# A change to a kernel

A Trainium2 kernel in raw Bass. Each change is traced through the code before it is run; then its result is given, and at the end why.

## The inputs

From the reference program:

~~~python
D_MODEL = 1024
BATCH = 1
SEQ = 512
DEPTH = 1
CHUNK = 64
CONV_WIDTH = 512
CONV_KERNEL = 31
RWKV_WIDTH = 512
RWKV_HEAD = 64
RWKV_HEADS = RWKV_WIDTH // RWKV_HEAD
LORA_W = 64
LORA_A = 64
LORA_G = 128
N_EXPERTS = 64
TOP_K = 8
N_GROUPS = 8
TOPK_GROUPS = 4
D_EXPERT = 256
D_SHARED = 256
ROUTED_SCALE = 2.5
EXPERT_BLOCK = 256
RMS_EPS = 1e-6
LN_EPS = 1e-5
GN_EPS = 64e-5
COL_CONV = 2 * CONV_WIDTH
COL_RWKV = 3 * RWKV_WIDTH + LORA_W + LORA_A + LORA_G
COL_GATE = 2 * D_MODEL
D_IN = COL_CONV + COL_RWKV + COL_GATE
kernel_name = 'hybrid_conv_rwkv7_moe_stream_encoder'
_drawn_inputs = setup_inputs
def setup_inputs(seed: int = 0) -> dict:
    key = jax.random.key(seed)
    keys = jax.random.split(key, 40)
    counter = [0]
    def nk():
        k = keys[counter[0]]
        counter[0] += 1
        return k
    def nrm(shape, scale):
        return jax.random.normal(nk(), shape, jnp.float32) * scale
    def gain(shape):
        return 1.0 + nrm(shape, 0.05)
    L, D, CW, RW = DEPTH, D_MODEL, CONV_WIDTH, RWKV_WIDTH
    return {
        'x': nrm((BATCH, SEQ, D), 1.0),
        'c': nrm((BATCH, D), 1.0),
        'w_ada': nrm((L, D, 6 * D), 0.5 * D ** -0.5),
        'b_ada': nrm((L, 6 * D), 0.02),
        'norm_mix_pre': gain((L, D)),
        'norm_mix_post': gain((L, D)),
        'norm_ffn_pre': gain((L, D)),
        'norm_ffn_post': gain((L, D)),
        'w_in': nrm((L, D, D_IN), D ** -0.5),
        'mu_shift': jax.random.uniform(nk(), (L, COL_RWKV), jnp.float32),
        'conv_w': nrm((L, CONV_KERNEL, CW), CONV_KERNEL ** -0.5),
        'conv_b': nrm((L, CW), 0.02),
        'conv_ln_g': gain((L, CW)),
        'conv_ln_b': nrm((L, CW), 0.02),
        'p_conv': nrm((L, CW, D), CW ** -0.5),
        'w0': nrm((L, RW), 1.0) - 1.5,
        'w2': nrm((L, LORA_W, RW), LORA_W ** -0.5),
        'a0': nrm((L, RW), 0.5),
        'a2': nrm((L, LORA_A, RW), 0.5 * LORA_A ** -0.5),
        'g2': nrm((L, LORA_G, RW), LORA_G ** -0.5),
        'k_k': 0.85 + nrm((L, RW), 0.05),
        'k_a': gain((L, RW)),
        'r_k': nrm((L, RWKV_HEADS, RWKV_HEAD), 0.1),
        'gn_g': gain((L, RW)),
        'gn_b': nrm((L, RW), 0.02),
        'p_rwkv': nrm((L, RW, D), RW ** -0.5),
        'w_o': nrm((L, D, D), D ** -0.5),
        'w_router': nrm((L, D, N_EXPERTS), D ** -0.5),
        'b_router': nrm((L, N_EXPERTS), 0.01),
        'we_gate': nrm((L, N_EXPERTS, D, D_EXPERT), D ** -0.5),
        'we_up': nrm((L, N_EXPERTS, D, D_EXPERT), D ** -0.5),
        'we_down': nrm((L, N_EXPERTS, D_EXPERT, D), D_EXPERT ** -0.5),
        'ws_gate': nrm((L, D, D_SHARED), D ** -0.5),
        'ws_up': nrm((L, D, D_SHARED), D ** -0.5),
        'ws_down': nrm((L, D_SHARED, D), D_SHARED ** -0.5),
    }
def setup_inputs(seed=0):
    import zlib
    import numpy as np
    out = dict(_drawn_inputs(seed))
    spreads = {}
    factors = {'norm_ffn_post': 4.123, 'conv_b': 2.874, 'conv_ln_b': 3.646, 'k_k': 3.247, 'gn_b': 5.184}
    for name, (base, spread) in spreads.items():
        noise = np.random.default_rng([zlib.crc32(name.encode()), seed]).standard_normal(out[name].shape)
        drawn = base * np.exp(spread * noise) if base else spread * noise
        out[name] = __import__('jax').numpy.asarray(drawn.astype(out[name].dtype))
    for name, factor in factors.items():
        out[name] = (out[name] * factor).astype(out[name].dtype)
    return out
~~~

## The kernel

This version passes the check below. Parts that the changes do not touch are left out, as marked.

~~~python
from contextlib import ExitStack
import concourse.bass as bass
from concourse import mybir
F32 = mybir.dt.float32
F32R = mybir.dt.float32r
BF16 = mybir.dt.bfloat16
I32 = mybir.dt.int32
U32 = mybir.dt.uint32
ALU = mybir.AluOpType
ACT = mybir.ActivationFunctionType
AX = mybir.AxisListType
P = 128
D = 1024
S = 512
KD = D // P
NT = S // P
# ... lines 17 to 22 left out
COL_CONV = 2 * CW
COL_RWKV = 3 * RW + LORA_W + LORA_A + LORA_G
COL_GATE = 2 * D
NE, NG, PER, TOPK, TOPG = 64, 8, 8, 8, 4
DE = 256
# ... lines 28 to 30 left out
N = 512
class Link:
    def __init__(self, engine, semaphore):
        self.engine, self.semaphore, self.count = engine, semaphore, 0
    def sign(self, instruction):
        self.count += 1
        instruction.then_inc(self.semaphore, 1)
        return self.count
    def wait(self, count=None):
        self.engine.wait_ge(self.semaphore, self.count if count is None else count)
    def __call__(self, instruction):
        self.sign(instruction)
        self.wait()
class Memory:
    def __init__(self, nc, stack):
# ... lines 46 to 51 stand in the diff
        self.semaphores.append(self.nc.alloc_semaphore(name=name))
        return self.semaphores[-1]
    def reset_semaphores(self):
# ... lines 55 to 66 left out
ADA = 6 * D // N
# ... lines 68 to 81 left out
USE = {item: sum(s == slot for _, s in STREAM[:_n]) for _n, (item, slot) in enumerate(STREAM)}
BEFORE_IT = {item: [i for i, s in STREAM[:_n] if s == slot][-1:] for _n, (item, slot) in enumerate(STREAM)}
PAIR = 2 * P
DIRECT = (2, 1, 1, 2)
Z_TILES = [(s, t) for s, (_, w) in enumerate(IN_SLICES) for t in range(w // P)]
NZ_RWKV, NZ_CONV, NZ_GATE = COL_RWKV // P, COL_CONV // P, COL_GATE // P
Z_KINDS = ([("value", i) for i in range(NZ_CONV // 2)] + [("sigmoid", i) for i in range(NZ_CONV // 2)]
           + [("rwkv", i) for i in range(3 * RW // P)] + [("gate", i) for i in range(NZ_GATE)]
           + [("rwkv", i) for i in range(3 * RW // P, NZ_RWKV)])
TAPS = CK * (CW // P)
def mod_part(keep, i):
    return keep.mod[:, i * N:i * N + N] if i < ADA - 2 else keep.gate2[:, (i - ADA + 2) * N:(i - ADA + 3) * N]
def project(nc, w, keep, mix):
    with ExitStack() as stack:
        m = Memory(nc, stack)
        with ExitStack() as first_use:
            mf = Memory(nc, first_use)
            x = mf.sb("x1", [P, NT, D])
            ring = mf.sb("ring1", [P, RING1, KD, N])
            hT = mf.sb("hT", [P, KD, S])
        h_hi = m.sb("h_hi", [P, KD, S], F32R)
# ... lines 103 to 149 left out
        for _, width in IN_SLICES:
# ... lines 151 to 166 left out
        def exact(ap):
            return ap.bitcast(F32)
# ... lines 169 to 172 left out
        def _(sp):
            sp.dma_start(x[:, :, :], w["x"][0].rearrange("(t p) d -> p t d", p=P)).then_inc(s_x, 16)
            for item, slot in STREAM:
# ... lines 176 to 182 left out
                if kind == "ada":
                    at, width, source = i * N, N, w["w_ada"][0]
# ... lines 185 to 187 left out
                if late:
                    rows = source[:, at:at + width].rearrange("(k p) n -> p k n", p=P)
                    sp.dma_start(ring[:, slot, 0:KD // 2, :], rows[:, 0:KD // 2, :]).then_inc(s_late, 16)
                    if i > FIRST:
                        free_wait(sp, ("ada", i - 1))
                    sp.dma_start(ring[:, slot, KD // 2:, :], rows[:, KD // 2:, :]).then_inc(s_slot[slot], 16)
                    parts = ()
                for c0, c1, landed in parts:
                    sp.dma_start(ring[:, slot, :, c0:c1],
                                 source[:, at + c0:at + c1].rearrange("(k p) n -> p k n", p=P)).then_inc(landed, 16)
# ... lines 198 to 201 left out
                if item == ("ada", FIRST):
                    for name, row in (("norm_mix_post", keep.mod[:, 2 * D:3 * D]), ("norm_ffn_pre", keep.mod[:, 4 * D:5 * D]),
                                      ("norm_ffn_post", keep.gate2[:, :])):
                        sp.dma_start(row, w[name][0].rearrange("(a n) -> a n", a=1).to_broadcast([P, D])).then_inc(s_gains, 16)
# ... lines 206 to 210 left out
        def _(pool):
# ... lines 212 to 222 left out
        def _(act):
# ... lines 224 to 227 left out
            for name, count in VEC_ROWS:
# ... lines 229 to 232 left out
                act.dma_start(vrows[r:r + count, :], src.rearrange("(r n) -> r n", n=P)).then_inc(s_vrows, 16)
# ... lines 234 to 241 left out
            act.activation(mean_sq[:, :], sums[:, :], ACT.Copy, scale=1.0 / D, bias=RMS_EPS).then_inc(s_sq, 1)
            act.wait_ge(s_rstd, 1)
            for t in range(0, NT, 2):
                act.activation(x[:, t, :], x[:, t, :], ACT.Copy, scale=rstd[:, t:t + 1]).then_inc(s_xA, 1)
            for k in range(KD):
                act.wait_ge(s_ht, k + 1)
                act.activation(hT[:, k, :], pt[k % 2][:, :], ACT.Copy).then_inc(s_hA, 1)
            def split(b):
# ... lines 250 to 255 left out
                act.activation(w_hi[:, b % 2, :, :], pair(ring, b), ACT.Copy).then_inc(s_whi, 1)
            def high(k):
# ... lines 258 to 272 left out
            for n, (s, t) in enumerate(Z_TILES):
# ... lines 274 to 279 left out
                elif kind == "value":
                    act.activation(upad[:, i, CK - 1:], z[:, :], ACT.Copy).then_inc(s_zA, 1)
# ... lines 282 to 285 left out
                else:
                    if i == NZ_GATE - 2:
                        act.wait_ge(s_glu, RT_)
                    act.activation(mix.gates[:, i, :], z[:, :], ACT.Sigmoid).then_inc(s_zA, 1)
# ... lines 290 to 292 left out
        def _(pe):
# ... lines 294 to 296 left out
            def columns_of(i, rows, column, first, last):
                for q in range(N // P):
                    at = i // 2 * (N // P) + q
# ... lines 300 to 381 left out
        def _(dve):
# ... lines 383 to 438 left out
            def h_low(k):
# ... lines 440 to 446 left out
                nc.vector.tensor_tensor(h_lo[:, k, :], hT[:, k, :], exact(h_hi[:, k, :]), ALU.subtract).then_inc(s_hlo, 1)
            def weights_low(b):
                dve.wait_ge(s_whi, b + 1)
                nc.vector.tensor_tensor(pair(ring_lo, b), pair(ring, b), exact(w_hi[:, b % 2, :, :]), ALU.subtract).then_inc(s_wlo, 1)
# ... lines 451 to 484 left out
            for n, (s, t) in enumerate(Z_TILES):
# ... lines 486 to 498 left out
                count = min(taps_of(n), TAPS - made)
# ... lines 500 to 508 left out
def rwkv(nc, w, keep, mix):
    with ExitStack() as stack:
# ... lines 511 to 524 left out
        before, upto = faded[:, :, :, 0:P], faded[:, :, :, 1:]
# ... lines 526 to 534 left out
        B = 32
# ... lines 536 to 547 left out
        KV = keep.mod[:, 0:3 * RT_ * HD].rearrange("p (c r v) -> p c r v", c=3, r=RT_)
# ... lines 549 to 600 left out
        mix.spilled = nc.dram_tensor("gate_columns", (P, NZ_GATE // 2, S), F32, kind="Internal").ap()
# ... lines 602 to 623 left out
        def _(sp):
            sp.dma_start(mix.spilled, mix.gates[:, NZ_GATE // 2:, :]).then_inc(s_spill, 16)
# ... lines 626 to 629 left out
        def _(pool):
# ... lines 631 to 674 left out
        def _(act):
# ... lines 676 to 681 left out
            def middle(r):
                act.wait_ge(s_scan, r + 1)
                act.activation(mid[:, r, :], cum[:, r, P // 2 - 1::P], ACT.Copy).then_inc(s_half, 1)
# ... lines 685 to 717 left out
            for r in range(RT_):
                act.wait_ge(s_lora, 2 * RT_ + r + 1)
                act.activation(gate_r[:, r, :], bank(4 + r), ACT.Copy).then_inc(s_loraA, 1)
            for r in range(RT_):
                act.wait_ge(s_rksum, r + 1)
                act.activation(bonus[:, r, :], bank(r), ACT.Copy).then_inc(s_rkA, 1)
# ... lines 724 to 726 left out
            for c in range(NT):
                act.wait_ge(s_T, c + 1)
                for q in range(2):
                    act.activation(ABT[:, c, RT_ * q:RT_ * q + RT_, :], tiles(2 * c + q), ACT.Copy).then_inc(s_TA, 1)
            def take_k(c):
# ... lines 732 to 735 left out
                act.activation(K_tok, bank(2), ACT.Copy).then_inc(s_KA, 1)
            def take_v(c):
# ... lines 738 to 742 left out
                act.activation(filled(Vpad), by_head(3), ACT.Copy).then_inc(s_VA, 1)
            def take_g0(c):
                act.wait_ge(s_G0, c + 1)
                act.wait_ge(s_pair, KINDS * c + 2)
                act.activation(k_[:, :, span(c)], tiles(2), ACT.Copy).then_inc(s_G0A, 1)
            def take_y0(c):
                act.wait_ge(s_Y0, c + 1)
                act.wait_ge(s_bonus, RT_)
                act.activation(v_[:, :, span(c)], tiles(3), ACT.Copy).then_inc(s_Y0A, 1)
            def take_kv(c):
                act.wait_ge(s_KV, c + 1)
                for q in range(2):
                    act.activation(KV[half(q), c, :, :], tiles(2)[half(q), :, half(q)], ACT.Copy).then_inc(s_KVA, 1)
            def take_b(c):
                act.wait_ge(s_B, c + 1)
                act.activation(aB[:, :, span(c)], tiles(3), ACT.Copy).then_inc(s_BA, 1)
            def take_z32(c):
# ... lines 760 to 762 left out
                for rows, cols in BLOCKS32:
                    act.activation(Z[rows, :, cols], two(4, rows)[:, :, cols], ACT.Copy).then_inc(s_z32A, 1)
            def take_x32(c):
                act.wait_ge(s_x32, c + 1)
                for rows, cols in BLOCKS32:
                    act.activation(XS[rows, c, :, cols], two(6, rows)[:, :, cols], ACT.Copy).then_inc(s_x32A, 1)
            def take_xt32(c):
                act.wait_ge(s_xt32, c + 1)
                for cols, rows in BLOCKS32:
                    act.activation(XTS[rows, c, :, cols], two(4, rows)[:, :, cols], ACT.Copy).then_inc(s_xt32A, 1)
            def take_z64(c):
                act.wait_ge(s_z64, c + 1)
                act.activation(Z[HD:P, :, 0:HD], two(6, slice(HD, P))[:, :, 0:HD], ACT.Copy).then_inc(s_z64A, 1)
            def take_xt64(c):
                act.wait_ge(s_xt64, c + 1)
                act.activation(XTS[0:HD, c, :, HD:P], two(4, slice(0, HD))[:, :, HD:P], ACT.Copy).then_inc(s_xt64A, 1)
# ... lines 779 to 782 left out
            def conv_root():
                act.wait_ge(s_cvarV, 1)
                count = link.sign(act.activation(conv_stat, conv_stat, ACT.Ln))
                link.wait(count)
# ... lines 787 to 792 left out
            for c in range(LAST_C):
# ... lines 794 to 799 left out
                if c == 0:
                    act.wait_ge(s_cm, 1)
                    act.activation(conv_stat, bank(4), ACT.Copy, scale=1.0 / CW).then_inc(s_cmV, 1)
# ... lines 803 to 831 left out
        def _(pe):
            pe.wait_ge(s_w, 48)
            pe.wait_ge(s_act, 2)
            for j, (weights, inputs) in enumerate(((loras[0:LORA_W, :], zr[0:LORA_W, 12, :]), (loras[LORA_W:P, :], zr[LORA_W:P, 12, :]),
                                                   (g2, zr[:, 13, :]))):
                for r in range(RT_):
                    if j == 2:
                        pe.wait_ge(s_loraA, RT_ + r + 1)
                    pe.matmul(bank(r if j == 0 else 4 + r), weights[:, r * P:(r + 1) * P], inputs, start=True, stop=True).then_inc(s_lora, 1)
# ... lines 841 to 1037 left out
        def _(dve):
# ... lines 1039 to 1049 left out
            for r in range(RT_):
                dve.wait_ge(s_half, r + 1)
                chunks = cum[:, r, :].rearrange("p (c t) -> p c t", c=NT)
                V.tensor_tensor(chunks, chunks, wide(mid[:, r, :].unsqueeze(2), [P, NT, P]), ALU.subtract).then_inc(s_cc, 1)
# ... lines 1054 to 1087 left out
            for b in range(P // B):
                rows = slice(B * b, B * b + B)
                V.transpose(L32[rows, :, :], every[rows, :, rows].rearrange("p g t -> p t g")).then_inc(s_L32, 1)
# ... lines 1091 to 1103 left out
            for j in range(B - 1):
                rows, cols = B - 1 - j, j + 1
# ... lines 1106 to 1120 left out
            for b in range(P // B):
                rows = slice(B * b, B * b + B)
                V.transpose(x_out[rows, :, rows].rearrange("p c t -> p t c"),
                            X32[rows, :, :].rearrange("p i k -> p k i")).then_inc(s_X32, 1)
            mask(LAST_C, 0)
            for b in range(P // B):
                rows = slice(B * b, B * b + B)
                V.transpose(xt_out[rows, :, rows].rearrange("p c t -> p t c"), X32[rows, :, :]).then_inc(s_X32, 1)
# ... lines 1129 to 1138 left out
            def next_state(c):
# ... lines 1140 to 1145 left out
                source = T1 if c else KV[:, 0, :, :]
# ... lines 1147 to 1161 left out
            def conv_centre(r):
                V.tensor_tensor(co[:, r, :], co[:, r, :], conv_stat, ALU.subtract).then_inc(s_cd, 1)
# ... lines 1164 to 1174 left out
            for c in range(NT):
# ... lines 1176 to 1183 left out
                else:
# ... lines 1185 to 1187 left out
                    elif c == 2:
# ... lines 1189 to 1199 left out
                    elif c == 2:
# ... lines 1201 to 1204 left out
MAXB = NE + S * TOPK // P - 1
NO_TOKEN, NO_ROW = 8 * S, 16 * S * TOPK
BIG = 1e30
def merge_route(nc, w, keep, mix, moe):
    with ExitStack() as stack:
        m = Memory(nc, stack)
        p_conv, p_rwkv, w_o, x = mix.p_conv, mix.p_rwkv, mix.w_o, mix.x
        sq, h2T = mix.tail[:, 0:RT_, :], mix.tail
        headones, br, sums, mean_sq, rstd = mix.headones, mix.br, mix.sums, mix.mean_sq, mix.rstd
# ... lines 1214 to 1219 stand in the diff
        spare = [0]
        def old(*shape):
            size = 1
            for n in shape:
                size *= n
            spare[0] += size
            assert spare[0] <= 8 * S
            flat = scratch[:, spare[0] - size:spare[0]]
            names = "abc"[:len(shape)]
            if len(shape) == 1:
                return flat
            return flat.rearrange("p (%s) -> p %s" % (" ".join(names), " ".join(names)), **dict(zip(names, shape)))
        wr = old(KD, NE)
        g8 = old(NT, NG, 8)
        scores, biased, sel, gated, left, rank = (old(NT, NE) for _ in range(6))
        values = old(NT, NE, 3)
        gs, top4, top8 = (old(NT, 8) for _ in range(3))
        gleft, gmask = old(NT, NG), old(NT, NG)
        total, over, tokf, pf, bf = old(NT), old(NT), old(3, NT), old(1), old(4)
        before = old(P)
        cnt, more, ends, done_, part = (old(NE) for _ in range(5))
# ... lines 1241 to 1245 left out
        bank = [m.bank(f"c{i}") for i in range(8)]
        s_pc = mix.s_pc
        m.semaphores.append(s_pc)
        s_pr, s_wo, s_x = (m.sem(f"p3_{n}_in") for n in ("p_rwkv", "w_o", "x"))
# ... lines 1250 to 1254 left out
        s_varV = m.sem("p3_variance")
        s_root = m.sem("p3_inverse_root")
        s_y = m.sem("p3_rwkv_out")
# ... lines 1258 to 1263 stand in the diff
        s_x1, s_xg = m.sem("p3_x1"), m.sem("p3_x1_gained")
        s_h2 = m.sem("p3_h2")
        s_st = m.sem("p3_stored")
        s_v, s_a = m.sem("p3_vector_chain"), m.sem("p3_scalar_chain")
        s_wr, s_ws = m.sem("p4_router_in"), m.sem("p4_shared_in")
# ... lines 1269 to 1276 left out
        s_done = m.sem("p4_tables_made")
        block = stack.enter_context(nc.Block())
        def vcol(name, i=0):
# ... lines 1280 to 1285 stand in the diff
            sp.dma_start(gates[:, KD:, :], mix.spilled).then_inc(s_gates, 16)
            sp.dma_start(w_o[:, :, :], w["w_o"][0].rearrange("(k p) n -> p k n", p=P)).then_inc(s_wo, 16)
            sp.dma_start(x[:, :, :], w["x"][0].rearrange("(t p) d -> p t d", p=P)).then_inc(s_x, 16)
            sp.dma_start(wr, w["w_router"][0].rearrange("(k p) n -> p k n", p=P)).then_inc(s_wr, 16)
            sp.dma_start(br[:, :], w["b_router"][0].rearrange("(a n) -> a n", a=1).to_broadcast([P, NE])).then_inc(s_wr, 16)
# ... lines 1291 to 1306 stand in the diff
            sp.wait_ge(s_wr, 32)
            moe.load_gate_up(sp, 3, 3)
            sp.wait_ge(s_st, 16 * 2 * NT)
        @block.gpsimd
        def _(pool):
            pool.iota(toki, [[P, NT]], base=0, channel_multiplier=1).then_inc(s_io, 1)
            pool.iota(pi, [[0, 1]], base=0, channel_multiplier=1).then_inc(s_io, 1)
            pool.iota(iota_i, [[1, S]], base=0, channel_multiplier=0).then_inc(s_io, 1)
# ... lines 1315 to 1318 left out
            pool.wait_ge(s_p, 2 * KD)
# ... lines 1320 to 1327 left out
        def _(act):
# ... lines 1329 to 1333 left out
            for r in range(RT_):
                act.wait_ge(s_varV, r + 1)
                logs.append(link.sign(act.activation(sq[:, r, :], sq[:, r, :], ACT.Ln)))
# ... lines 1337 to 1342 stand in the diff
                               bias=RMS_EPS).then_inc(s_mean, 1)
            def out_squares(t):
                for half in range(2):
                    act.wait_ge(s_o, 2 * t + half + 1)
                    if t == 0 and half == 0:
                        act.wait_ge(s_pV, 2 * KD)
# ... lines 1349 to 1355 left out
            def x1_squares(t):
                for half in range(2):
                    act.wait_ge(s_x1, 2 * t + half + 1)
                    link(act.activation(stat, x[:, t, cols(half)], ACT.Square, accum_out=sums[:, 1, t, half:half + 1]))
                mean(1, t)
            def take_turned(t):
# ... lines 1362 to 1365 left out
                act.activation(h2T[:, 0:4, t * P:(t + 1) * P], bank[4][:, :].rearrange("p (k s) -> p k s", k=4),
                               ACT.Copy).then_inc(s_tA, 1)
# ... lines 1368 to 1370 left out
            def sigmoid(t):
                act.wait_ge(s_s, t + 1)
                if t >= 2:
                    act.wait_ge(s_sV, t - 1)
# ... lines 1375 to 1380 stand in the diff
                if t == NT - 1:
                    score(t - 1)
                elif t:
# ... lines 1384 to 1388 left out
            for t in range(NT):
# ... lines 1390 to 1394 left out
                act.activation(hT[:, t % 2, :, :], bank[4][:, 0:2 * P].rearrange("p (k s) -> p k s", k=2),
                               ACT.Copy).then_inc(s_htA, 1)
                act.wait_ge(s_dn, t + 1)
                for half in range(2):
                    act.activation(moe.shared[:, t, cols(half)], bank[5 + half][:, :], ACT.Copy).then_inc(s_dnA, 1)
        @block.tensor
        def _(pe):
# ... lines 1402 to 1407 left out
            for j, (p_w, src, s_in, s_ready) in enumerate(((p_conv, co, s_pc, None), (p_rwkv, y, s_pr, s_y))):
# ... lines 1409 to 1411 left out
                for dt in range(KD):
# ... lines 1413 to 1415 left out
                    if n >= 3:
                        pe.wait_ge(s_pV, n - 2)
                    for r in range(RT_):
# ... lines 1419 to 1433 stand in the diff
                for half in range(2):
                    if t:
                        pe.wait_ge((s_tA, s_tV)[half], t)
# ... lines 1437 to 1450 left out
            def shared_up(t):
                pe.wait_ge(s_ws, 48)
# ... lines 1453 to 1456 left out
            def shared_down(t):
# ... lines 1458 to 1468 left out
                for half in range(2):
                    for k in range(2):
                        mm = pe.matmul(bank[5 + half][:, :], hT[:, t % 2, k, :], wsd[:, k, cols(half)],
# ... lines 1472 to 1511 left out
        def _(dve):
# ... lines 1513 to 1518 left out
            def gate_product(n):
                dve.wait_ge(s_p, n + 1)
                if n == KD:
                    dve.wait_ge(s_gates, 16)
                gated = V.tensor_tensor(gates[:, n, :], gates[:, n, :], bank[5 + n % 3][:, :], ALU.mult)
                if n < KD:
                    gated.then_inc(s_pV, 1)
                else:
                    link(gated)
                    dve.wait_ge(s_pV, n - KD + 1)
                    V.tensor_tensor(gates[:, n - KD, :], gates[:, n - KD, :], gates[:, n, :], ALU.add).then_inc(s_pV, 1)
# ... lines 1530 to 1534 left out
            for r in range(RT_):
                dve.wait_ge(s_root, r + 1)
                link(V.scalar_tensor_tensor(out=y[:, r, :], in0=y[:, r, :], scalar=HD ** 0.5, in1=sq[:, r, :],
                                            op0=ALU.mult, op1=ALU.mult))
                link(V.tensor_scalar(y[:, r, :], y[:, r, :], vcol("gn_g", r), vcol("gn_b", r), ALU.mult, ALU.add))
                link(V.tensor_tensor(y[:, r, :], y[:, r, :], mix.bonus[:, r, :], ALU.add))
# ... lines 1541 to 1548 stand in the diff
            V.tensor_copy(moe.iota[:, :], iota_i).then_inc(s_iota, 1)
            link.sign(V.tensor_scalar(tokf[:, 1, :], tokf[:, 0, :], float(-NO_TOKEN), None, ALU.add))
            link.sign(V.tensor_scalar(tokf[:, 2, :], tokf[:, 0, :], float(TOPK), float(-NO_ROW), ALU.mult, ALU.add))
            dve.wait_ge(s_x, 16)
            gt, g2row, shift = keep.mod[:, 2 * D:3 * D], keep.mod[:, 4 * D:5 * D], keep.mod[:, 3 * D:4 * D]
            def out_gated(t):
                for half in range(2):
                    dve.wait_ge(s_osq, 2 * t + half + 1)
                    V.tensor_tensor(h2[:, t, cols(half)], bank[(2 * t + half) % 4][:, :], gt[:, cols(half)], ALU.mult).then_inc(s_og, 1)
            def x1_made(t):
                dve.wait_ge(s_r, 2 * t + 1)
                for half in range(2):
                    dve.wait_ge(s_og, 2 * t + half + 1)
                    V.scalar_tensor_tensor(out=x[:, t, cols(half)], in0=h2[:, t, cols(half)], scalar=rstd[:, 0, t:t + 1],
                                           in1=x[:, t, cols(half)], op0=ALU.mult, op1=ALU.add).then_inc(s_x1, 1)
# ... lines 1564 to 1606 left out
            def tabulate():
# ... lines 1608 to 1612 left out
                link(V.reciprocal(over, total))
                link.sign(V.tensor_tensor(rank, rank, sel, ALU.subtract))
                for t in range(NT):
                    link.sign(V.tensor_scalar(values[:, t, :, 0], gated[:, t, :], over[:, t:t + 1], SCALE, ALU.mult, ALU.mult))
# ... lines 1617 to 1623 left out
                for j in range(3):
                    link(V.tensor_copy(parts[:, :, :, j], whole))
                    if j < 2:
                        link(V.tensor_tensor(whole, whole, parts[:, :, :, j], ALU.subtract))
            def hidden(t):
                dve.wait_ge(s_sA, t + 1)
                link(V.tensor_tensor(sig[:, t % 2, :], sig[:, t % 2, :], bank[t][:, 0:DE], ALU.mult))
                if t >= 2:
                    dve.wait_ge(s_ht, t - 1)
# ... lines 1633 to 1638 stand in the diff
                take_turned(t - 2)
                out_gated(t)
                if t == 3:
# ... lines 1642 to 1650 left out
            link(V.tensor_scalar(left, sel, -1.0, 4.0 * S, ALU.add, ALU.mult))
# ... lines 1652 to 1654 left out
            for j in range(2, NT):
                link(V.tensor_scalar(part, cnt, float(j * P), None, ALU.is_gt))
                link(V.tensor_tensor(more, more, part, ALU.add))
# ... lines 1658 to 1661 left out
            link(V.tensor_tensor(part, done_, more, ALU.mult))
            link(V.tensor_reduce(bf[:, 2:3], done_, AX.X, ALU.add))
            link(V.tensor_reduce(bf[:, 3:4], part, AX.X, ALU.add))
# ... lines 1665 to 1667 left out
            link(V.tensor_scalar(part[:, 0:1], pf, float(NE), None, ALU.is_lt))
            link(V.tensor_scalar(bf[:, 3:4], bf[:, 3:4], 0.0, float(S - P), ALU.max, ALU.min))
            link(V.tensor_scalar(part[:, 1:2], part[:, 0:1], -1.0, 1.0, ALU.mult, ALU.add))
            link(V.tensor_tensor(bf[:, 1:2], bf[:, 3:4], part[:, 1:2], ALU.mult))
            link(V.tensor_tensor(bf[:, 2:3], bf[:, 2:3], part[:, 1:2], ALU.mult))
            link(V.tensor_tensor(part[:, 2:3], pf, part[:, 0:1], ALU.mult))
            V.tensor_tensor(bf[:, 0:1], bf[:, 2:3], part[:, 2:3], ALU.add).then_inc(s_blk, 1)
# ... lines 1675 to 1677 left out
def plan_experts(nc, m, w, keep, moe):
    moe.RING = 4
    with ExitStack() as first_use:
        raw = Memory(nc, first_use)
        gate_up = [moe.x1] + [raw.sb(f"gate_up{i}", [P, NT, D]) for i in range(1, moe.RING)]
    low = [moe.low0] + [m.sb(f"gate_up_low{i}", [P, 2, KD, DE], F32R) for i in range(1, moe.RING)]
    moe.gate_up = [t[:, :, :].rearrange("p a d -> p (a d)").rearrange("p (j k n) -> p j k n", j=2, k=KD) for t in gate_up]
    moe.low = low
    order = (2, 1, 0, 3)
    moe.gate_up, moe.low = [moe.gate_up[i] for i in order], [moe.low[i] for i in order]
    moe.down = m.sb("down_ring", [P, moe.RING, 2, D])
    moe.place = m.sb("place", [P, NT, NE])
    moe.parts = m.sb("table_parts", [P, NT, NE, 3, 3], BF16)
    moe.iota = m.sb("iota", [P, S])
    moe.blocks = m.sb("blocks", [1, 2, P], I32)
    moe.n_blocks = m.sb("n_blocks", [1, 1], I32)
    moe.offsets = m.sb("offsets", [P, 2])
    moe.xg = m.sb("xg", [P, 4, D])
    moe.s_gate_up = [m.sem(f"expert_gate_up{i}_in") for i in range(moe.RING)]
    moe.s_down = [m.sem(f"expert_down{i}_in") for i in range(moe.RING)]
    moe.rows = nc.dram_tensor("expert_rows", (S * TOPK, D), F32, kind="Internal").ap()
# ... lines 1699 to 1702 left out
    def load_gate_up(engine, expert, slot):
        for j, part in enumerate(halves):
            engine.dma_start(moe.gate_up[slot][:, j, :, :], of(part, expert)).then_inc(moe.s_gate_up[slot], 16)
    def load_down(engine, expert, slot):
        engine.dma_start(moe.down[:, slot, :, :], of(last, expert)).then_inc(moe.s_down[slot], 16)
    moe.load_gate_up, moe.load_down = load_gate_up, load_down
def experts(nc, w, keep, moe):
    with ExitStack() as stack:
        m = Memory(nc, stack)
        RING = moe.RING
# ... lines 1713 to 1726 left out
        py = [m.bank(f"py{i}") for i in range(2)]
# ... lines 1728 to 1747 left out
        def exact(ap):
            return ap.bitcast(F32)
        def piece(i):
            return slice(i * KD // PIECES, (i + 1) * KD // PIECES)
        def steps(engine, stages, last=None):
# ... lines 1753 to 1761 left out
            count = engine.value_load(moe.n_blocks[0:1, 0:1], min_val=NE, max_val=MAXB)
# ... lines 1763 to 1794 left out
        def _(sp):
            def weights(b, u):
# ... lines 1797 to 1811 left out
            count = sp.value_load(moe.n_blocks[0:1, 0:1], min_val=NE, max_val=MAXB)
# ... lines 1813 to 1821 left out
            sp.wait_ge(s_y, count)
            sp.dma_start(moe.x1[:, :, :], keep.x1_dram.rearrange("(t p) d -> p t d", p=P)).then_inc(moe.s_x1, 16)
        @block.gpsimd
        def _(pool):
# ... lines 1826 to 1846 left out
        def _(act):
            def high(i):
                def code(b, u, first):
# ... lines 1850 to 1852 left out
                    act.activation(w_hi[:, u % 2, :, piece(i), :], moe.gate_up[u % RING][:, :, piece(i), :], ACT.Copy).then_inc(s_hi, 1)
# ... lines 1854 to 1858 left out
            def x_high(b, u, first):
                act.wait_ge(s_x, b + 1)
                taken(act, s_gu, b, 2)
                for half in range(2):
                    act.activation(x_hi[:, u % 2, 4 * half:4 * half + 4, :], px[half][:, :].rearrange("p (k s) -> p k s", k=4),
                                   ACT.Copy).then_inc(s_xhi, 1)
            def hiddenT(b, u, first):
                act.wait_ge(s_h, b + 1)
                taken(act, s_y, b, 2)
                act.activation(hT[:, u % 2, :, :], ph[:, 0:2 * P].rearrange("p (k s) -> p k s", k=2), ACT.Copy).then_inc(s_hA, 1)
            def y_half(b, u, first):
                act.wait_ge(s_y, b + 1)
                left(act, b, u)
                act.activation(y[:, u % 2, 0:N], py[0][:, :], ACT.Copy).then_inc(s_yA, 1)
            steps(act, [(2, high(0)), (2, high(1)), (0, hiddenT), (2, high(2)), (2, high(3)), (1, sigmoid), (2, x_high), (0, y_half)])
        @block.tensor
        def _(pe):
# ... lines 1876 to 1891 left out
            def turn_x(b, u, first):
# ... lines 1893 to 1895 left out
                rows = moe.xg[:, u % 4, :].rearrange("p (d k) -> p k d", k=KD)
# ... lines 1897 to 1899 left out
            def turn_hidden(b, u, first):
                pe.wait_ge(s_hid, b + 1)
                taken(pe, s_hA, b, 1)
                rows = hid[:, u % 2, :].rearrange("p (d k) -> p k d", k=2)
# ... lines 1904 to 1912 left out
            def down(b, u, first):
# ... lines 1914 to 1917 left out
                weights = moe.down[:, u % RING, :, :]
# ... lines 1919 to 1925 left out
        def _(dve):
# ... lines 1927 to 1936 left out
            def low(i):
                def code(b, u, first):
                    split_of(dve, s_hi, b, i)
                    V.tensor_tensor(moe.low[u % RING][:, :, piece(i), :], moe.gate_up[u % RING][:, :, piece(i), :],
                                    exact(w_hi[:, u % 2, :, piece(i), :]), ALU.subtract).then_inc(s_lo, 1)
                return code
            def x_low(b, u, first):
                for half in range(2):
                    dve.wait_ge(s_xhi, 2 * b + (half + 1))
                    ks = slice(4 * half, 4 * half + 4)
                    V.tensor_tensor(x_lo[:, u % 2, ks, :], px[half][:, :].rearrange("p (k s) -> p k s", k=4),
                                    exact(x_hi[:, u % 2, ks, :]), ALU.subtract).then_inc(s_xlo, 1)
# ... lines 1949 to 1973 left out
def combine(nc, w, keep, moe, out):
    with ExitStack() as stack:
        m = Memory(nc, stack)
        H = TOPK // 2
        rows = m.sb("rows6", [P, NT, TOPK, D])
# ... lines 1979 to 1983 left out
        bank = [m.bank(f"e{i}") for i in range(2 * NT)]
# ... lines 1985 to 1990 left out
        s_o, s_st = m.sem("p6_out"), m.sem("p6_stored")
# ... lines 1992 to 1995 left out
        def cols(half):
            return slice(half * N, half * N + N)
        @block.sync
        def _(sp):
            for t in range(LAST):
                sp.dma_start(rows[:, t, 0:H, :], expert_rows[t][:, 0:H, :]).then_inc(s_pe_in[t], 16)
                sp.dma_start(rows[:, t, H:TOPK, :], expert_rows[t][:, H:TOPK, :]).then_inc(s_dve_in[t], 16)
            for half in range(2):
                sp.dma_start(rows[:, LAST, 0:H, cols(half)], expert_rows[LAST][:, 0:H, cols(half)]).then_inc(s_pe_in[LAST + half], 16)
                sp.dma_start(rows[:, LAST, H:TOPK, cols(half)],
                             expert_rows[LAST][:, H:TOPK, cols(half)]).then_inc(s_dve_in[LAST + half], 16)
            for t in range(NT):
                for half in range(2):
                    sp.wait_ge(s_o, 2 * t + half + 1)
                    sp.dma_start(out[0, t * P:(t + 1) * P, cols(half)], x1[:, t, cols(half)]).then_inc(s_st, 16)
            sp.wait_ge(s_st, 16 * 2 * NT)
        @block.tensor
        def _(pe):
# ... lines 2014 to 2022 left out
        def _(pool):
# ... lines 2024 to 2027 left out
        def _(act):
            link = Link(act, s_a)
            for t in range(NT):
# ... lines 2031 to 2033 left out
                act.activation(sq[:, 0, :], y[:, t, cols(0)], ACT.Square, accum_out=first[:, t, 0:1]).then_inc(s_half, 1)
# ... lines 2035 to 2040 left out
        def _(dve):
# ... lines 2042 to 2044 left out
            def tree(t, cs):
                V.tensor_tensor(rows[:, t, H:H + 2, cs], rows[:, t, H:H + 2, cs], rows[:, t, H + 2:TOPK, cs],
# ... lines 2047 to 2049 left out
                V.tensor_tensor(rows[:, t, H, cs], rows[:, t, H, cs], rows[:, t, H + 1, cs], ALU.add).then_inc(s_tree, 1)
                trees[1] += 1
            def add(t, half):
                dve.wait_ge(s_tree, trees[1])
                dve.wait_ge(s_sum, 2 * t + half + 1)
                V.tensor_tensor(y[:, t, cols(half)], rows[:, t, H, cols(half)], bank[2 * t + half][:, :], ALU.add).then_inc(s_y, 1)
            def gated(t, half):
                dve.wait_ge(s_y, 2 * t + half + 1)
                V.scalar_tensor_tensor(out=scaled[:, t, cols(half)], in0=y[:, t, cols(half)], scalar=D ** 0.5, in1=gt[:, cols(half)],
                                       op0=ALU.mult, op1=ALU.mult).then_inc(s_gt, 1)
            def finish(t):
                dve.wait_ge(s_r, t + 1)
                dve.wait_ge(moe.s_x1, 16)
                for half in range(2):
                    dve.wait_ge(s_gt, 2 * t + half + 1)
                    V.scalar_tensor_tensor(out=x1[:, t, cols(half)], in0=scaled[:, t, cols(half)], scalar=rstd[:, t:t + 1],
                                           in1=x1[:, t, cols(half)], op0=ALU.mult, op1=ALU.add).then_inc(s_o, 1)
            for t in range(LAST):
                dve.wait_ge(s_dve_in[t], 16)
                tree(t, slice(0, D))
# ... lines 2070 to 2074 left out
            for half in range(2):
                dve.wait_ge(s_dve_in[LAST + half], 16)
                tree(LAST, cols(half))
# ... lines 2078 to 2083 left out
def layer(nc, w, out):
    with ExitStack() as stack:
        m = Memory(nc, stack)
        keep = Names()
        keep.gate2 = m.sb("gate2_row", [P, D])
# ... lines 2089 to 2094 left out
        keep.x1_dram = nc.dram_tensor("x1_rows", (S, D), F32, kind="Internal").ap()
        keep.h2_dram = nc.dram_tensor("h2_rows", (S, D), F32, kind="Internal").ap()
        with ExitStack() as mix_stack:
# ... lines 2098 to 2105 stand in the diff
            mix.s_w = mm.sem("lora_weights_in")
            project(nc, w, keep, mix)
# ... lines 2108 to 2113 stand in the diff
            mm.sb("p_conv_kept", [P, RT_, D])
            mix.p_rwkv = mm.sb("p_rwkv", [P, RT_, D])
# ... lines 2116 to 2121 stand in the diff
        moe = Names()
        moe.shared = m.sb("shared", [P, NT, D])
        with ExitStack() as first_use:
            moe.x1 = Memory(nc, first_use).sb("x1_again", [P, NT, D])
        moe.low0 = m.sb("gate_up_low0", [P, 2, KD, DE], F32R)
        moe.s_x1 = m.sem("p6_x1_in")
# ... lines 2128 to 2133 left out
_INS = ["x", "c", "w_ada", "b_ada", "norm_mix_pre", "norm_mix_post", "norm_ffn_pre", "norm_ffn_post", "w_in",
        "mu_shift", "conv_w", "conv_b", "conv_ln_g", "conv_ln_b", "p_conv", "w0", "w2", "a0", "a2", "g2", "k_k",
        "k_a", "r_k", "gn_g", "gn_b", "p_rwkv", "w_o", "w_router", "b_router", "we_gate", "we_up", "we_down",
        "ws_gate", "ws_up", "ws_down"]
def kernel(**inputs):
# ... lines 2139 to 2143 left out
    for name in _INS:
        a = np.ascontiguousarray(inputs[name])
        arrays[f"in_{name}"] = a
        w[name] = nc.dram_tensor(f"in_{name}", a.shape, mybir.dt.from_np(a.dtype), kind="ExternalInput").ap()
    out = nc.dram_tensor("out_rows", (1, S, D), F32, kind="ExternalOutput").ap()
# ... lines 2149 to 2151 left out
~~~

## The check

Each version is built for the chip and then run in the instruction-level simulator with its race detector on. The run must end, and the outputs must be finite and agree with the reference within bounds. A version can fail by a data race, a semaphore race, a deadlock, NaN or inf, wrong values, a read of memory that it has not written, or a refusal by the build. The simulator fills memory that was never written with NaN and refuses most reads of bytes that still belong to an earlier tile.

## Change 1, to the kernel above

~~~diff
--- before.py
+++ after.py
@@ -46,6 +46,8 @@
         self.nc, self.stack, self.semaphores = nc, stack, []
     def sb(self, name, shape, dtype=F32):
         return self.stack.enter_context(self.nc.sbuf_tensor(name, shape, dtype))
+    def over(self, name, shape, dtype, at):
+        return self.nc.alloc_sbuf_tensor_at(name, shape, dtype, offset=at)
     def bank(self, name, shape=None):
         return self.stack.enter_context(self.nc.psum_tensor(name, shape or [P, N], F32))
     def sem(self, name):
@@ -1214,6 +1216,12 @@
         co, y, gates, vec = mix.co, mix.zr[:, 0:4, :], mix.gates, keep.vec
         stat = gates[:, NZ_GATE - 3, :]
         h2 = moe.xg
+        wo_parts = [m.over(f"w_o_high{i}", [P, count, D], F32R, at)
+                    for i, (count, at) in enumerate(((4, mix.p_conv_at), (2, mix.co_at), (2, mix.gates_at + 4 * KD * S)))]
+        wo_hi = [wo_parts[0][:, k, :] if k < 4 else wo_parts[k // 2 - 1][:, k % 2, :] for k in range(KD)]
+        wo_lo = m.over("w_o_low", [P, KD, D], F32R, mix.w_o_at)
+        m_lo = m.over("gated_low", [P, KD, S], F32R, mix.gates_at)
+        m_hi = m.over("gated_high", [P, 2, KD, P], F32R, mix.zr_at)
         ws = mix.late[:, :, :, :].rearrange("p j r s -> p j (r s)").rearrange("p j (k n) -> p j k n", k=KD)
         wsd = co[:, :, :].rearrange("p r s -> p (r s)").rearrange("p (k n) -> p k n", k=2)
         scratch = mix.zr[:, 6:14, :].rearrange("p a s -> p (a s)")
@@ -1258,6 +1266,8 @@
         s_p = m.sem("p3_projected")
         s_pV = m.sem("p3_projected_taken")
         s_o = m.sem("p3_out_projected")
+        s_woA, s_woV = m.sem("p3_w_o_high"), m.sem("p3_w_o_low")
+        s_mA, s_mV = m.sem("p3_gated_high"), m.sem("p3_gated_low")
         s_osq, s_og = m.sem("p3_out_squares"), m.sem("p3_out_gated")
         s_mean = m.sem("p3_mean_squares")
         s_r = m.sem("p3_rstd")
@@ -1280,6 +1290,12 @@
             return vec[:, VEC_AT[name] + i:VEC_AT[name] + i + 1]
         def cols(half):
             return slice(half * N, half * N + N)
+        def exact(ap):
+            return ap.bitcast(F32)
+        PARTS = ((0, 0, 6), (0, 6, KD)) + tuple((t, 0, KD) for t in range(1, NT))
+        def gated_part(i):
+            t, k0, k1 = PARTS[i]
+            return gates[:, k0:k1, t * P:(t + 1) * P], m_hi[:, t % 2, k0:k1, :]
         @block.sync
         def _(sp):
             sp.dma_start(p_rwkv[:, :, :], w["p_rwkv"][0].rearrange("(k p) n -> p k n", p=P)).then_inc(s_pr, 16)
@@ -1291,16 +1307,15 @@
             sp.wait_ge(s_y, RT_)
             for j, name in enumerate(("ws_gate", "ws_up")):
                 sp.dma_start(ws[:, j, :, :], w[name][0].rearrange("(k p) n -> p k n", p=P)).then_inc(s_ws, 16)
-            sp.wait_ge(s_p, KD)
-            sp.dma_start(wsd, w["ws_down"][0].rearrange("(k p) n -> p k n", p=P)).then_inc(s_ws, 16)
-            sp.wait_ge(s_p, 2 * KD)
-            sp.wait_ge(s_pV, 2 * KD)
-            moe.load_gate_up(sp, 0, 0)
             for t in range(NT):
                 sp.wait_ge(s_x1, 2 * t + 2)
                 sp.dma_start(keep.x1_dram[t * P:(t + 1) * P, :], x[:, t, :]).then_inc(s_st, 16)
                 sp.wait_ge(s_h2, t + 1)
                 sp.dma_start(keep.h2_dram[t * P:(t + 1) * P, :], h2[:, t, :]).then_inc(s_st, 16)
+                if t == 2:
+                    sp.wait_ge(s_o, 2 * NT)
+                    sp.dma_start(wsd, w["ws_down"][0].rearrange("(k p) n -> p k n", p=P)).then_inc(s_ws, 16)
+                    moe.load_gate_up(sp, 0, 0)
             moe.load_gate_up(sp, 1, 1)
             moe.load_gate_up(sp, 2, 2)
             sp.wait_ge(s_done, 1)
@@ -1337,6 +1352,22 @@
             for r in range(RT_):
                 link.wait(logs[r])
                 act.activation(sq[:, r, :], sq[:, r, :], ACT.Exp, scale=-0.5).then_inc(s_root, 1)
+            def gated_high(i):
+                t, _, k1 = PARTS[i]
+                act.wait_ge(s_pV, KD + k1)
+                if t >= 2:
+                    act.wait_ge(s_o, 2 * (t - 2) + 2)
+                source, high = gated_part(i)
+                act.activation(high, source, ACT.Copy).then_inc(s_mA, 1)
+            act.wait_ge(s_wo, 16)
+            act.wait_ge(s_p, KD)
+            for k in range(KD):
+                if k >= 6:
+                    act.wait_ge(s_pV, KD + 2 * (k - 5))
+                act.activation(wo_hi[k], w_o[:, k, :], ACT.Copy).then_inc(s_woA, 1)
+            act.wait_ge(s_p, 2 * KD)
+            for i in range(3):
+                gated_high(i)
             def mean(kind, t):
                 link(act.activation(mean_sq[:, kind, t:t + 1], sums[:, kind, t, 0:1], ACT.Identity, bias=sums[:, kind, t, 1:2]))
                 act.activation(mean_sq[:, kind, t:t + 1], mean_sq[:, kind, t:t + 1], ACT.Copy, scale=1.0 / D,
@@ -1375,6 +1406,8 @@
                 act.activation(sig[:, t % 2, :], bank[t][:, 0:DE], ACT.Sigmoid).then_inc(s_sA, 1)
             for t in range(NT):
                 out_squares(t)
+                if t + 2 < NT:
+                    gated_high(t + 3)
                 if t == NT - 1:
                     take_turned(t - 1)
                 x1_squares(t)
@@ -1419,15 +1452,20 @@
                         mm = pe.matmul(bank[5 + n % 3][:, :], p_w[:, r, dt * P:(dt + 1) * P], src[:, r, :],
                                        start=(r == 0), stop=(r == RT_ - 1))
                     mm.then_inc(s_p, 1)
-            pe.wait_ge(s_wo, 16)
-            pe.wait_ge(s_pV, 2 * KD)
             pe.wait_ge(s_varV, RT_)
             def out_half(t, half):
                 if t >= 2:
                     pe.wait_ge(s_og, 2 * (t - 2) + half + 1)
                 for k in range(KD):
-                    mm = pe.matmul(bank[(2 * t + half) % 4][:, :], gates[:, k, t * P:(t + 1) * P],
-                                   w_o[:, k, cols(half)], start=(k == 0), stop=(k == KD - 1))
+                    if half == 0:
+                        pe.wait_ge(s_mV, t + 1 + (t > 0 or k >= 6))
+                        if t == 0:
+                            pe.wait_ge(s_woV, k + 1)
+                    high, low = m_hi[:, t % 2, k, :], m_lo[:, k, t * P:(t + 1) * P]
+                    for i, (rows, weights) in enumerate(((high, wo_hi[k]), (low, wo_hi[k]),
+                                                         (high, wo_lo[:, k, :]))):
+                        mm = pe.matmul(bank[(2 * t + half) % 4][:, :], rows, weights[:, cols(half)],
+                                       start=(k == 0 and i == 0), stop=(k == KD - 1 and i == 2))
                 mm.then_inc(s_o, 1)
             def turn(t):
                 pe.wait_ge(s_h2, t + 1)
@@ -1541,8 +1579,20 @@
                 V.tensor_tensor(y[:, r, :], y[:, r, :], mix.gate_r[:, r, :], ALU.mult).then_inc(s_y, 1)
                 if r < 3:
                     gate_product(3 + r)
+            def out_weight_low(k):
+                dve.wait_ge(s_woA, k + 1)
+                V.tensor_tensor(wo_lo[:, k, :], w_o[:, k, :], exact(wo_hi[k]), ALU.subtract).then_inc(s_woV, 1)
+            def gated_low(i):
+                dve.wait_ge(s_mA, i + 1)
+                t, k0, k1 = PARTS[i]
+                source, high = gated_part(i)
+                V.tensor_tensor(m_lo[:, k0:k1, t * P:(t + 1) * P], source, exact(high), ALU.subtract).then_inc(s_mV, 1)
             for n in range(6, 2 * KD):
                 gate_product(n)
+                if n >= KD:
+                    out_weight_low(n - KD)
+            for i in range(3):
+                gated_low(i)
             dve.wait_ge(s_io, 4)
             link.sign(V.tensor_copy(tokf[:, 0, :], toki))
             link(V.tensor_copy(pf, pi))
@@ -1633,6 +1683,7 @@
                 V.tensor_tensor(gu[:, t % 2, :], sig[:, t % 2, :], bank[t][:, DE:2 * DE], ALU.mult).then_inc(s_sV, 1)
             for t in range(2):
                 out_gated(t)
+                gated_low(t + 3)
                 x1_made(t)
                 h2_made(t)
             for t in range(2, NT):
@@ -2098,8 +2149,11 @@
             mm = Memory(nc, mix_stack)
             mix = Names()
             keep.mod = mm.sb("mod", [P, 5 * D])
+            mix.gates_at = nc.sbuf_base
             mix.gates = mm.sb("gates", [P, NZ_GATE, S])
+            mix.zr_at = nc.sbuf_base
             mix.zr = mm.sb("zr", [P, NZ_RWKV, S])
+            mix.co_at = nc.sbuf_base
             mix.co = mm.sb("co", [P, RT_, S])
             mix.taps = mm.sb("taps", [P, N_TAP])
             mix.headones = mm.sb("head_ones", [P, P])
@@ -2108,6 +2162,7 @@
             mix.late = mm.sb("gate_r_and_bonus", [P, 2, RT_, S])
             mix.gate_r, mix.bonus = mix.late[:, 0, :, :], mix.late[:, 1, :, :]
             mix.s_pc = mm.sem("p_conv_in")
+            mix.p_conv_at = nc.sbuf_base
             with ExitStack() as ahead:
                 mix.p_conv = Memory(nc, ahead).sb("p_conv", [P, RT_, D])
             rwkv(nc, w, keep, mix)
@@ -2116,6 +2171,7 @@
             mix.br = mm.sb("b_router", [P, NE])
             mix.sums = mm.sb("sums3", [P, 2, NT, 2])
             mix.mean_sq, mix.rstd = mm.sb("mean_sq3", [P, 2, NT]), mm.sb("rstd3", [P, 2, NT])
+            mix.w_o_at = nc.sbuf_base
             mix.w_o = mm.sb("w_o", [P, KD, D])
             mix.x = mm.sb("x3", [P, NT, D])
             mix.tail = mm.sb("squares_and_h2T", [P, KD, S])
~~~

### Trace

1. The diff, hunk by hunk.
   - `Memory.over` places a tensor at a byte offset.
   - `merge_route` gains `wo_parts`/`wo_hi` (over p_conv, co and part of gates), `wo_lo` (over w_o), `m_lo` (over gates) and `m_hi` (over zr).
   - Four semaphores are added: `s_woA`, `s_woV`, `s_mA`, `s_mV`.
   - `exact`, `PARTS` and `gated_part` are added.
   - On SP, the `ws_down` load and `load_gate_up(sp, 0, 0)` move behind `s_o` 8, inside trip t == 2.
   - ACT gains eight weight copies and five `gated_high`.
   - PE loses the waits on `s_wo` and `s_pV` and issues three matmuls per k into banks 0..3.
   - DVE gains eight `out_weight_low` and five `gated_low`.
   - `layer` records five offsets from `nc.sbuf_base`.

2. Sizes of the overlays, per partition. `wo_parts[0]` is 4*1024*4 = 16384 bytes, the size of `p_conv`. Part 1 is 8192, the size of `co`. Part 2 is 8192 at gates + 16384, which is gates rows 8..11. `wo_lo` is 32768, equal to `w_o`. `m_lo` is 16384, gates rows 0..7. `m_hi` is 2*8*128*4 = 8192, zr rows 0..3, which are `y`. Every overlay stays inside its named host.

3. Are the previous users of those hosts finished?
   - ACT's `act.wait_ge(s_p, KD)` follows the eight p_conv groups, so p_conv and co have been read.
   - For k = 6 the wait is `s_pV` 10: products 8 and 9 are done and rows 8, 9 are dead. For k = 7 it is 12, freeing rows 10, 11.
   - `m_hi` starts after `s_p` 16, the last read of `y`.
   - `gated_high(0)` waits for `s_pV` 14, and its rows 0..5 are complete with n = 13. Parts 1 and 2 wait for 16.
   - On these hosts' old contents the order holds.

4. In-place subtraction: `wo_lo[k]` covers the bytes of `w_o[k]`, and `m_lo` those of its `gates` source, with the same pattern and element size, so each element is read and written at one address. ACT's reads come first through `s_woA` and `s_mA`. DVE's own earlier writes of gates are ordered through `s_pV`, then ACT, then `s_mA`.

5. PE counts.
   - For t = 0 the wait is `s_mV` 1 for k < 6 and 2 after it. For t = 1 it is 3, for t = 2 it is 4, for t = 3 it is 5; these match PARTS indices 0/1, 2, 3, 4.
   - `s_woV` reaches k + 1 in order, and implies `s_wo`. The second half follows the first on PE.
   - Each group starts at k = 0, i = 0 and stops at k = 7, i = 2: one group per bank, 512 columns. Both operands are F32R.

6. Can ACT and DVE block each other? `out_weight_low(6)` comes at n = 14, when `s_pV` is already 15, so ACT's copy 6 can run. In the loop, ACT does `out_squares(0)`, then `gated_high(3)`, which waits for `s_o` 2. DVE does `out_gated(0)`, then `gated_low(3)`. Trip 1 does part 4 after `s_o` 4. The `m_hi` slot t % 2 is reused only after both halves of t - 2. No cycle appears among these lines. `shared_up` waits for `s_ws` 48, which now needs `s_o` 8; PE's call order is left out, so that point stays open.

7. Who else writes the bytes of the new overlays while PE still needs them? The `moe` tensors must be laid against the `mix` ones. `moe = Names()` stands outside the `mix_stack` block, so `moe.shared` begins where `mod` began. Offsets from that base:
   - mix: mod 0..20480, gates ..53248, zr ..81920, co ..90112, then taps (4*N_TAP bytes), headones 512 and late 16384, so p_conv starts at about 107008 + 4*N_TAP and is 16384 long.
   - moe: shared ..16384, x1/low0 ..32768, gate_up1..3 and their lows ..81920, down ..114688, place ..115712, parts (4*64*9*2 = 4608) ..120320, iota 120320..122368, blocks ..123392, then two small tensors, then xg.

8. Test of that layout. gate_up3 comes out at 65536..81920, and `scratch`, zr rows 6..13, is 53248 + 12288 = 65536..81920. The same range explains why slot 3 loads only after `s_done`. Slot 0, gate_up2, is 49152..65536 and covers `m_hi`, which fits its move behind `s_o` 8. The two columns therefore agree. Lines 2128 to 2133 come after these allocations' start and are left out; an allocation there ahead of `plan_experts` is not visible.

9. Slots 1 and 2 (32768..49152 and 16384..32768) cover `m_lo` and gates rows 8..11. They load after the t loop, behind `s_o` 8. wsd goes over co, also behind `s_o` 8. These loads are ordered after PE's reads.

10. Now `moe.iota`, 120320..122368. p_conv ends at about 123392 + 4*N_TAP and begins at about 107008 + 4*N_TAP. For iota to escape, p_conv would have to begin at 122368 or later, which needs N_TAP of about 3840 or more, 15 KiB of taps. `TAPS` is 31*4 = 124. With 124, p_conv is about 107504..123888 and `wo_hi[3]`, its last row of 4096 bytes, is about 119792..123888. So all of iota lies inside `wo_hi[3]`.

11. When is iota written? DVE runs `gated_low(0..2)`, waits `dve.wait_ge(s_io, 4)`, then `V.tensor_copy(moe.iota[:, :], iota_i).then_inc(s_iota, 1)`. Nothing there waits for `s_o`; the first DVE wait that depends on an out-projection is `s_osq` in `out_gated(0)`, later. PE's `out_half(0, 0)` at k = 3 needs only `s_mV` 1 and `s_woV` 4, both raised by DVE before the copy. Its reads of `wo_hi[3]`, and those of half 1, may fall before, during or after the iota write. The engines are ordered only by semaphores, as the Trainium skill's architecture page says, and none joins these two.

12. Does it also damage data for certain? `out_half(2, 0)` needs `s_mV` 4, which `gated_low(3)` gives after the iota copy in DVE's program. So for t = 2 and 3, PE reads iota's position numbers as part of the high half of w_o rows 384..511, whatever the timing. Before the change the same iota copy was safe: p_conv was dead after `s_p` 8, which DVE had seen through `gate_product`.

13. `h2 = moe.xg` starts just past 123392, so its first few hundred bytes also lie in `wo_hi[3]` if taps are about 496 bytes. `out_gated(0)` writes them while later matmuls still read that row. This is a second unordered overlap of the same kind.

14. Ranking: the unordered DVE write of `moe.iota` against PE's reads of `wo_hi[3]` comes first, in trip t = 0. Wrong values in later trips follow from the same overlap, but the race detector meets the access pair earlier. The residual doubt is the unseen allocations of step 8 and the PE order of step 6. The forecast is a data race.

Verdict before the run: it fails with a data race (chance of passing: 12 in 100).

### Result

The version read memory that it had not written, or went out of bounds.

~~~text
RuntimeError: Attempt to read data for sbuf tensor w_o_high0_3511 (id: 82) accessed memory that's potentially conflicting with
  - iota (line 48, 
~~~

## Trying a fix

Steps 10 to 13 found it: the message, cut after "line 48,", refuses a read of w_o_high0 over bytes of iota. A repair must take wo_hi[3] off iota and xg alike; zr rows 4 and 5 hold exactly 4096 bytes, whereas delaying the iota copy leaves the xg overlap.

~~~diff
--- before.py
+++ after.py
@@ -1218,6 +1218,8 @@
         h2 = moe.xg
         wo_parts = [m.over(f"w_o_high{i}", [P, count, D], F32R, at)
-                    for i, (count, at) in enumerate(((4, mix.p_conv_at), (2, mix.co_at), (2, mix.gates_at + 4 * KD * S)))]
-        wo_hi = [wo_parts[0][:, k, :] if k < 4 else wo_parts[k // 2 - 1][:, k % 2, :] for k in range(KD)]
+                    for i, (count, at) in enumerate(((3, mix.p_conv_at), (1, mix.zr_at + 4 * 4 * S), (2, mix.co_at),
+                                                     (2, mix.gates_at + 4 * KD * S)))]
+        wo_hi = [wo_parts[0][:, k, :] if k < 3 else wo_parts[1][:, 0, :] if k == 3 else wo_parts[k // 2][:, k % 2, :]
+                 for k in range(KD)]
         wo_lo = m.over("w_o_low", [P, KD, D], F32R, mix.w_o_at)
         m_lo = m.over("gated_low", [P, KD, S], F32R, mix.gates_at)
~~~

The three rows left on p_conv end near 119808, below iota at 120320. They still meet place and parts, likely written only after the out-projection. Row 3 fills zr rows 4 and 5, between m_hi and scratch, and slot 0 overwrites them only after s_o 8. No count changes. Left-out Pool writes, an unseen use of those rows, or the open s_ws 48 order could still fail it. Chance of passing: 77 in 100.

The patched version passed the check.

The pass confirms that with `wo_hi[3]` off the bytes of `iota` and `xg`, the three matmul products stay within bounds in simulation; the patched version was not run on a chip. It cures the fault, adds no wait and keeps the whole change. That `place` and `parts` are written late, and that zr rows 4 and 5 are free, rested on left-out lines. The rows on `p_conv` and `co` also lie on `moe.down`, which the try did not name; no printed line of `merge_route` writes it, and that it stays unwritten until the out-projection is done rests on left-out lines too. No other printed place needs the same mend.

## Why change 1 failed

The deciding rule comes from the check's own text: most reads of bytes that still belong to an earlier tile are refused. Step 12 shows that such a read occurs on every schedule; which trip raised the message is not shown. A chip would be harmed: PE would multiply by position numbers instead of weights, as the code shows.

The trace in hindsight. Steps 7 to 12 reached the right pair; step 14 chose the wrong kind of failure. It put the unordered DVE write first because that pair can meet in trip t = 0. Step 12 had just established the stronger fact, that for t = 2 and 3 PE reads the other tile's bytes "whatever the timing", but step 14 counted that as wrong values only. The pair at t = 0 may fall either way round. The trace assumed that the detector reports the pair before the ownership check; nothing printed says so.

Step 13's finding of a second overlap is right on these sizes. The patched version does not have it, since part 0 ends below `iota` at 120320 and the moved row lies in zr.

Step 6's open question about `shared_up` and `s_ws` is not the reported fault, and the patched version passed with that order unchanged.

To carry over. When a change extends a dead buffer's life under a new name at a fixed offset, sum the offsets of every other tile on those bytes and find its first write. If a read under the new name is ordered after that write, expect the ownership refusal; a pair that nothing orders may be reported as a race instead.
